# A change to a kernel

A Trainium2 kernel in raw Bass. Each change is traced through the code before it is run; then its result is given, and at the end why.

## The inputs

From the reference program:

~~~python
D_MODEL = 1024
BATCH = 1
SEQ = 512
DEPTH = 2
N_A_LAYERS = DEPTH // 2
N_B_LAYERS = DEPTH - N_A_LAYERS
D_FF = 2816
RWKV_HEAD = 64
RWKV_HEADS = D_MODEL // RWKV_HEAD
LORA_DECAY = 64
LORA_AAA = 64
LORA_GATE = 160
RWKV_LN_EPS = 64e-5
N_SHIFT_MIX = 6
DIFF_HEAD = 64
DIFF_HEADS = D_MODEL // (2 * DIFF_HEAD)
DIFF_V_HEAD = 2 * DIFF_HEAD
Q_BLOCK = 128
NORM_EPS = 1e-6
SUBLN_EPS = 1e-5
DEPTH_2 = 1
GRID_W = 64
CTX_LEN = 256
MLA_HEADS = 8
MLA_NOPE = 64
MLA_ROPE = 32
MLA_V = 64
Q_LORA = 256
KV_LORA = 128
MLA_WIDTH = MLA_HEADS * MLA_V
NA_HEADS = 8
NA_DIM = 64
NA_KR = 8
NA_KC = 16
NA_WIDTH = NA_HEADS * NA_DIM
ROPE_THETA = 10000.0
EPS = 1e-6
KV_SPLITS = (KV_LORA, MLA_ROPE, NA_WIDTH, NA_WIDTH)
Q_SPLITS = (Q_LORA, MLA_WIDTH, NA_WIDTH, NA_WIDTH, D_MODEL, D_MODEL)
KV_COLS = KV_LORA + MLA_ROPE + 2 * NA_WIDTH
IN_WIDTH = KV_COLS + Q_LORA + MLA_WIDTH + 2 * NA_WIDTH + 2 * D_MODEL
_drawn_inputs = setup_inputs
def setup_inputs(seed=0):
    out = dict(first_inputs(seed))
    for name, value in second_inputs(seed + 1).items():
        if name != "x":
            out[name + "_2"] = value
    return out
def setup_inputs(seed=0):
    import zlib
    import numpy as np
    out = dict(_drawn_inputs(seed))
    spreads = {}
    factors = {'ffn_norm': 3.217,
     'mix_norm': 4.511,
     'rwkv_w1': 8.0,
     'rwkv_w2': 8.0,
     'rwkv_a0': 4.823,
     'rwkv_k_k': 64.0,
     'rwkv_k_a': 8.0,
     'rwkv_ln_g': 53.89,
     'rwkv_ln_b': 50.595,
     'kv_norm': 6.767,
     'k_norm': 8.0,
     'diff_q_norm': 8.0,
     'diff_subln': 64.0,
     'ctx_2': 7.004,
     'c_ctx_2': 2.956,
     'b_mod_2': 8.0,
     'norm_g_2': 8.0,
     'g_cq_2': 8.0,
     'w_uq_2': 6.849,
     'g_ckv_2': 8.0,
     'rpb_2': 64.0}
    for name, (base, spread) in spreads.items():
        noise = np.random.default_rng([zlib.crc32(name.encode()), seed]).standard_normal(out[name].shape)
        drawn = base * np.exp(spread * noise) if base else spread * noise
        out[name] = __import__('jax').numpy.asarray(drawn.astype(out[name].dtype))
    for name, factor in factors.items():
        out[name] = (out[name] * factor).astype(out[name].dtype)
    return out
~~~

## The kernel

This version passes the check below. Parts that the changes do not touch are left out, as marked.

~~~python
import math
from contextlib import ExitStack
import numpy as np
import concourse.bass as bass
from concourse import mybir
F32 = mybir.dt.float32
F32R = mybir.dt.float32r
ALU = mybir.AluOpType
ACT = mybir.ActivationFunctionType
AX_X = mybir.AxisListType.X
P = 128
C = 1024
# ... lines 13 to 22 left out
MLA_HEADS, NOPE, ROPE, MLA_V = 8, 64, 32, 64
QK = NOPE + ROPE
# ... lines 25 to 32 left out
MISC_BANK, TURNING = 7, 7
# ... lines 34 to 49 left out
    def at(self, key):
        return self.sem, self.count[key]
    def by(self, key):
        self.made += self.step
        assert self.count[key] == self.made, (key, self.count[key], self.made)
        return self.sem, self.step
    def last(self):
        return self.sem, self.total
class Steps:
    def __init__(self, sem):
        self.sem, self.made = sem, 0
    def by(self):
        self.made += 1
        return self.sem, 1
    def now(self):
        return self.sem, self.made
# ... lines 66 to 80 left out
def program(nc, I, K, out):
    with ExitStack() as ctx:
        def sb(name, shape, dt=F32, on=None):
            return (on or ctx).enter_context(nc.sbuf_tensor(name, shape, dt))
        def signal(name, keys=(), step=1):
            return Signal(ctx.enter_context(nc.semaphore(name)), keys, step)
# ... lines 87 to 117 left out
        span, at = {}, 0
        for n, w in (("ckv", 128), ("kr", 32), ("kb", 512), ("vb", 512), ("cq", 256), ("za", 512),
# ... lines 120 to 150 left out
        layer["cq"] = dense(w_in2, c0=span["cq"][0], c1=span["cq"][1])
        layer["uq"] = dense(w_uq, step=4 * QK)
# ... lines 153 to 169 left out
        jobs, block_jobs, emptied = [], {}, {}
# ... lines 171 to 177 left out
        def add_jobs(stage, bi, by, n, extras=0, paired=False, width=T):
# ... lines 179 to 196 left out
        def add_dense(stage, by, n=None, **kw):
# ... lines 198 to 486 left out
        add_dense("cq", "act")
        for i in range(2):
            squared.expect(("cq", i))
        column_plan("cq")
        operand_plan("cq", 2)
        add_dense("uq", "act", n=4)
        close("uq")
        ATTN_ORDER = woven(MLA_HEADS, 5 * TB, LANES, False)
# ... lines 495 to 548 left out
        rope_in, window_in = signal("rope_in", ("cos", "sin", "swap"), 16), signal("window_in", [0], 16)
# ... lines 550 to 554 left out
        ps = ctx.enter_context(nc.psum_tensor("banks", [P, 8, T], F32))
# ... lines 556 to 562 left out
        attn_sums = {name: sb(f"{name}_sums", [P, MLA_HEADS, TB]) for name in ("mla", "na")}
# ... lines 564 to 649 left out
        with ExitStack() as ph:
            with ExitStack() as ph2:
                mod_tmp = sb("mod_tmp", [P, 3, T], on=ph2)
            o_mla = sb("mla_out", [P, MLA_HEADS // 2, T], on=ph)
            with ExitStack() as ph2:
                ka = sb("mla_keys", [QK, MLA_HEADS, KEYS], on=ph2)
                qa = sb("mla_queries", [QK, MLA_HEADS, T], on=ph2)
                va = sb("mla_values", [P, KEY_TILES, MLA_HEADS * MLA_V], on=ph2)
                with ExitStack() as ph3:
                    cosm = sb("cosines", [QK, T], on=ph3)
                    sinm = sb("sines", [QK, T], on=ph3)
                    small = sb("mla_tmp", [P, 2, T], on=ph3)
                    ckv = sb("ckv_hi", [P, 1, T], F32R, on=ph3), sb("ckv_lo", [P, 1, T], F32R, on=ph3)
                    cckv = sb("cckv_hi", [P, 1, CTX], F32R, on=ph3), sb("cckv_lo", [P, 1, CTX], F32R, on=ph3)
                    cq = sb("cq_hi", [P, 2, T], F32R, on=ph3), sb("cq_lo", [P, 2, T], F32R, on=ph3)
                    swap = sb("swap", [QK, QK], on=ph3)
# ... lines 666 to 681 left out
                gtmp = sb("gated_tmp", [P, 2, T], on=ph2)
        with ExitStack() as ph:
            normed = sb("normed", [P, KC, T], on=ph)
            o_rows = sb("out_rows", [P, TB, C], on=ph)
        f32 = lambda a: a.bitcast(F32)
        joined = lambda a: a.rearrange("p q t -> p (q t)")
        chunks = lambda a: a.rearrange("p (c t) -> p c t", t=CHUNK)
        blocks = lambda a: a.rearrange("p (b t) -> p b t", t=P)
        heads_ = lambda a: a.rearrange("p (q n) -> p q n", n=HEAD)
        two_ident = op[1][:, 2, 0:P]
        LAM_INIT = 0.8 - 0.6 * math.exp(-0.3 * 1)
        def mix_at(n, k):
            if n in ("w1", "r"):
                return rkv[0][:, k]
# ... lines 696 to 701 stand in the diff
                    self.t = [x[:, 4 * lane + i // 2, (i % 2) * HT:(i % 2 + 1) * HT] for i in range(8)]
                    self.ar, self.bt, self.kt = ar_[:, lane], bk_[:, lane, 0], bk_[:, lane, 1]
                    self.av, self.w, self.mq, self.nq = av_[:, lane], blocks(op_raw[:, 0, 4 * lane]), mq_[:, lane], nq_[:, lane]
                    self.bn, self.kn, self.vn = (nat_[:, lane, i] for i in range(3))
                    self.inv, self.inv_t, self.xm, self.mh = (blocks(op[0][:, 4 * lane + i]) for i in range(4))
                    self.ml = blocks(m_lo[:, lane])
                else:
                    first, second = third[:, 0], third[:, 1]
                    paired = lambda a: a.rearrange("p (q a t) -> p q a t", a=2, t=P)
                    self.t = [first[:, i * HT:(i + 1) * HT] for i in range(8)]
                    self.mq, self.nq = paired(first[:, 8 * HT:12 * HT]), paired(second[:, 0:4 * HT])
                    self.ar = paired(second[:, 4 * HT:6 * HT])
                    self.bt, self.kt = second[:, 6 * HT:7 * HT], second[:, 7 * HT:8 * HT]
                    self.av, self.w = blocks(second[:, 8 * HT:10 * HT]), blocks(second[:, 10 * HT:12 * HT])
# ... lines 716 to 722 left out
                                                           self.mq[:, :, 0, :])
                self.sm = stat[:, lane]
                self.last = chunks(self.t[2])[:, :, CHUNK - 1:CHUNK]
        wkv_ready, carry_clear = signal("wkv_constants", [0]), signal("carry_clear", [0])
        rcol_turned, rcol_ready = signal("rstd_turned", [0]), signal("rstd_column_ready", [0])
        lam_sum, lam_dots = signal("lambda_spread", [0]), signal("lambda_dots", ["read", "dots"])
        lam_exp, lam_ready = signal("lambda_exp", [0]), signal("lambda_ready", [0])
        sc_ready = signal("silu_c_ready", [0])
        ctx_turned, ctx_kept = signal("ctx_turned_pe", range(KC)), signal("ctx_kept", range(KC))
        normed_ctx = signal("ctx_normed", range(KC))
        normed_x = signal("x_normed", range(KC))
        mod_ready = signal("mod_ready", [0])
        kr_swapped, kr_sin = signal("rope_key_swapped", [0]), signal("rope_key_sin", [0])
# ... lines 736 to 742 stand in the diff
        def pe_program(pe):
            def fence(stage):
                for sem, value in ends[stage]:
                    pe.wait_ge(sem, value)
            def dense_pass(stage, operand, ready, natural=False, spans=None, extra=None, extra_ready=None, hook=None):
                for bi, ids in enumerate(layer[stage]):
                    width, made = units[ids[0]]["width"], block_jobs[stage, bi]
                    for ui, uid in enumerate(ids):
                        u = units[uid]
                        pe.wait_ge(*weights_lo.at(uid))
                        for j in made:
                            job = jobs[j]
                            c0, m = spans[job["i"]] if spans else (job["i"] * P, P)
# ... lines 756 to 786 left out
            def rms_pass(name, fed, free, tiles=KC, w=T):
                pe.wait_ge(*summed.at((fed, tiles - 1)))
                pe.wait_ge(*free)
                nc.tensor.matmul(ps[:, MISC_BANK, 0:w], ones[:, :], sq_sum[:, 0:w], start=True,
                                 stop=True).then_inc(*rms_sum.by(name))
            def column_sums(name, parts, free):
                c = 0
                pe.wait_ge(*free)
                for sources, w in parts:
                    for tb in range(w // P):
                        for i, src in enumerate(sources):
                            mm = nc.tensor.matmul(ps[:, MISC_BANK, c:c + 1], src[:, tb * P:(tb + 1) * P], ones[:, 0:1],
# ... lines 799 to 801 left out
            def spread(part, c, w=T):
                for tb in range(w // P):
                    mm = nc.tensor.matmul(ps[:, MISC_BANK, tb * P:(tb + 1) * P],
# ... lines 805 to 816 left out
            def head_sums(kind, i, free):
                pe.wait_ge(*head_sq.at((kind, i)))
                pe.wait_ge(*free)
                nc.tensor.matmul(ps[:, MISC_BANK], headsum[:, :], sq[:, i % 2], start=True,
# ... lines 821 to 824 left out
            for i in range(2):
                mm = nc.tensor.transpose(ps[:, MISC_BANK, i * P:(i + 1) * P], packs[:, i], ident[:, :])
# ... lines 827 to 833 left out
                    mm = nc.tensor.transpose(ps[:, jobs[job]["bank"], tb * P:(tb + 1) * P],
                                             x_rows[:, tb, k * P:(k + 1) * P], ident[:, :])
# ... lines 836 to 854 left out
                            mm = nc.tensor.matmul(ps[p0:p0 + c1 - c0, job["bank"]], ring_raw[:, u["ring"], kk, c0:c1],
                                                  mix_at(n, k), start=k == 0, stop=k == KC - 1)
# ... lines 857 to 861 left out
            def between(kind, n, k):
                if kind == "turn":
                    pe.wait_ge(*fill_act.at(("row", n)))
                    for j in range(4):
                        mm = nc.tensor.transpose(ps[:, MISC_BANK, 2 * j:2 * j + 2], row[0:2, j * P:(j + 1) * P], ident[0:2, 0:2])
                    mm.then_inc(*fill_pe.by(("turn", n, 0)))
                elif kind == "mod":
# ... lines 869 to 873 left out
                    mm = nc.tensor.matmul(ps[0:2, MISC_BANK], sc[:, k], ring_raw[:, units[uid]["ring"], k % 2, :],
# ... lines 875 to 877 left out
                else:
# ... lines 879 to 887 left out
                    mm = nc.tensor.matmul(ps[:, MISC_BANK], joined(ring_raw[:, units[uid]["ring"]])[:, k * P:(k + 1) * P],
# ... lines 889 to 900 left out
                def at(event):
                    return m, half, event
# ... lines 903 to 1079 left out
            def first_keys(bi, ui):
                if bi == 0 and ui == 2:
                    rms_pass("kv", "ffn01", rms_root.at("ffn01"))
                    pe.wait_ge(*rms_ready.at("kv"))
                    for tb in range(TB):
                        mm = nc.tensor.matmul(ps[:, MISC_BANK, tb:tb + 1], rstd[0:1, tb * P:(tb + 1) * P], ones[0:1, 0:1],
# ... lines 1086 to 1095 left out
            def first_queries(bi, ui):
                if bi == 0 and ui == 2:
                    rms_pass("q", "ffn10", head_root.at(("k", 7)))
                elif bi == 0 and ui == 3:
                    pe.wait_ge(*lam_in.at(0))
                    pe.wait_ge(*rms_root.at("q"))
                    nc.tensor.matmul(ps[:, MISC_BANK, 0:256], ones[0:1, :], lam[0:1, 0:256], start=True,
# ... lines 1103 to 1107 left out
            def head_columns(i):
# ... lines 1109 to 1111 left out
                for tb in range(TB):
                    c = ((i - HEAD_TAIL) * TB + tb) * 2
                    mm = nc.tensor.matmul(ps[:, MISC_BANK, c:c + 2], sq[:, i % 2, tb * P:(tb + 1) * P],
# ... lines 1115 to 1125 left out
                        mm = nc.tensor.matmul(ps[e * HEAD:(e + 1) * HEAD, jobs[job]["bank"], tb * P:(tb + 1) * P],
                                              head_cols[:, i, tb, e:e + 1].broadcast_to([P, HEAD]), ident[:, :],
                                              start=True, stop=True)
# ... lines 1129 to 1165 left out
            def turn_ctx(bi):
                if 1 <= bi <= 4:
# ... lines 1168 to 1172 left out
                    for k in (2 * bi - 2, 2 * bi - 1):
                        for tb in range(CTX // P):
                            mm = nc.tensor.transpose(ps[:, MISC_BANK, k % 2 * CTX + tb * P:k % 2 * CTX + (tb + 1) * P],
# ... lines 1176 to 1185 left out
            dense_pass("ckv", op, lambda k: op_lo.at(("h", k)), spans=[(0, P), (NOPE, QK)],
# ... lines 1187 to 1192 left out
            pe.wait_ge(*latent_normed.at("ckv"))
# ... lines 1194 to 1196 left out
            pe.wait_ge(*latent_normed.at("cckv"))
            nc.tensor.matmul(ps[0:QK, MISC_BANK], swap[NOPE:QK, :], ka[NOPE:QK, 0, 0:T], start=True,
                             stop=True).then_inc(*kr_swapped.by(0))
            dense_pass("uk", ckv, lambda k: op_lo.at(("ckv", k)), extra=cckv,
                       extra_ready=lambda k: op_lo.at(("cckv", k)))
            dense_pass("uv", ckv, lambda k: op_lo.at(("ckv", k)), natural=True, extra=cckv,
                       extra_ready=lambda k: op_lo.at(("cckv", k)))
            dense_pass("cq", op, lambda k: op_lo.at(("h", k)))
            for i in range(2):
                pe.wait_ge(*squared.at(("cq", i)))
            column_sums("cq", [((sq[:, 0], sq[:, 1]), T)], kr_sin.at(0))
            pe.wait_ge(*rms_inv.at("cq"))
            spread("cq", 0)
            def swaps(bi, ui):
# ... lines 1211 to 1218 stand in the diff
                probs_, turned_ = probs[name]
                for hd, lane, s in ATTN_ORDER:
                    A, B = 2 * lane, 2 * lane + 1
                    flat = ps[:, A:B + 1].rearrange("p a b -> p (a b)")
                    tb, s = divmod(s, 5)
                    if s == 0:
                        if lane % 2 == 0 and tb:
                            pe.wait_ge(*lane_dve[lane].at((name, "o", hd, tb - 1)))
                        elif lane % 2 == 0 and hd >= LANES:
                            pe.wait_ge(*lane_dve[lane].at((name, "o", hd - LANES, TB - 1)))
                        lhs, rhs, rhs_ctx = scores(hd, tb)
                        nc.tensor.matmul(ps[:, A], lhs, rhs, start=True, stop=True)
                        nc.tensor.matmul(ps[:, B, 0:CTX], lhs, rhs_ctx, start=True,
# ... lines 1232 to 1247 left out
            fence("uq")
            pe.wait_ge(*q_done.at(MLA_HEADS - 1))
            pe.wait_ge(*kr_spread.at(0))
            attention("mla", lambda hd, tb: (qa[:, hd, tb * P:(tb + 1) * P], ka[:, hd, 0:T], ka[:, hd, T:KEYS]),
# ... lines 1252 to 1272 left out
                            mm = nc.tensor.matmul(ps[e * HEAD:(e + 1) * HEAD, jobs[job]["bank"], tb * P:(tb + 1) * P],
                                                  attn_sums[name][:, 2 * k + e, tb:tb + 1].broadcast_to([P, HEAD]),
                                                  ident[:, :], start=True, stop=True)
# ... lines 1276 to 1280 left out
            column_sums("final", [((sq_sum,), T)], q_sin.at(MLA_HEADS - 1))
# ... lines 1282 to 1289 left out
                    mm = nc.tensor.transpose(ps[:, jobs[job]["bank"], tb * P:(tb + 1) * P],
                                             normed[:, k, tb * P:(tb + 1) * P], ident[:, :])
                mm.then_inc(*out_turned.by(k))
        def act_program(act):
# ... lines 1294 to 1327 left out
            def root(name, dst, free=None, channels=C, w=T):
# ... lines 1329 to 1331 left out
                nc.scalar.activation(dst, ps[:, MISC_BANK, 0:w], ACT.Sqrt, bias=eps[:, EPS_NORM:EPS_NORM + 1],
                                     scale=1.0 / channels).then_inc(*rms_root.by(name))
            def root_columns(name, n=TB, channels=C):
                act.wait_ge(*rms_sum.at(name))
                nc.scalar.activation(rcols[:, 0:n], ps[:, MISC_BANK, 0:n], ACT.Sqrt, bias=eps[:, EPS_NORM:EPS_NORM + 1],
# ... lines 1337 to 1377 left out
            def head_sqrt(kind, i, free):
# ... lines 1379 to 1381 left out
                nc.scalar.activation(kv_tmp[:, :], ps[:, MISC_BANK], ACT.Sqrt, bias=eps[:, EPS_NORM:EPS_NORM + 1],
# ... lines 1383 to 1419 left out
            for place, (lane, m, half, step) in enumerate(WKV_ORDER):
                for kind, n in FILL_ACT.get(place, ()):
                    act.wait_ge(*fill_pe.at(("mod" if kind == "row" else kind, n, KC - 1)))
                    if kind == "r":
                        if n >= 2:
                            act.wait_ge(*done_in(lane_dve, n - 2, 1, "bonus0"))
                        nc.scalar.activation(op_raw[:, 1, n % 2], ps[:, MISC_BANK], ACT.Copy).then_inc(*fill_act.by(("r", n)))
                    elif kind == "v":
                        nc.scalar.activation(v_[:, n % 2], ps[:, MISC_BANK], ACT.Copy).then_inc(*fill_act.by(("v", n)))
                    else:
                        nc.scalar.activation(row[:, :], ps[0:2, MISC_BANK], ACT.Copy).then_inc(*fill_act.by(("row", n)))
# ... lines 1431 to 1435 left out
                def at(event):
                    return m, half, event
# ... lines 1438 to 1560 left out
            nc.scalar.activation(head_cols.rearrange("p i t e -> p (i t e)"),
                                 ps[:, MISC_BANK, 0:2 * TB * (KC - HEAD_TAIL)], ACT.Sqrt,
# ... lines 1563 to 1621 left out
            square("ckv", 0, small[:, 0], emptied_at(block_jobs["ckv", 0][0]), summed.at(("ffn11", KC - 1)))
            square("ckv", 1, o_mla[:, 2, 0:CTX], emptied_at(block_jobs["ckv", 0][2]), None, w=CTX)
            root_columns("ckv", TB + CTX // P, channels=P)
            put_hi("ckv", 0, ckv[0][:, 0], small[:, 0], latent_normed.at("ckv"), scale=vec("g_ckv_2"))
            put_hi("cckv", 0, cckv[0][:, 0], o_mla[:, 2, 0:CTX], latent_normed.at("cckv"), scale=vec("g_ckv_2"))
# ... lines 1627 to 1640 left out
            convert_all("cq")
            act.wait_ge(*kr_done.at("x"))
            act.wait_ge(*op_lo.at(("cckv", 0)))
            for i, job in enumerate(block_jobs["cq", 0]):
                act.wait_ge(*done_at("cq", 0, i))
                nc.scalar.activation(o_mla[:, i], ps[:, jobs[job]["bank"]], ACT.Copy).then_inc(*evac_a.by(job))
            for i in range(2):
                square("cq", i, o_mla[:, i], emptied_at(block_jobs["cq", 0][i]), rms_sum.at("ckv"))
            root_columns("cq", channels=2 * P)
            for i in range(2):
                put_hi("cq", i, cq[0][:, i], o_mla[:, i], latent_normed.at(("cq", i)), scale=vec("g_cq_2", i))
            for bi, ids in enumerate(layer["uq"]):
                for uid in ids:
                    convert(uid)
                for i, job in enumerate(block_jobs["uq", bi]):
                    act.wait_ge(*done_at("uq", bi, i))
                    nc.scalar.activation(qa[:, 4 * bi + i], ps[0:QK, jobs[job]["bank"]], ACT.Copy).then_inc(*evac_a.by(job))
# ... lines 1658 to 1671 left out
            fence("uq")
            act.wait_ge(*q_done.at(MLA_HEADS - 1))
            attention("mla", QK ** -0.5)
# ... lines 1675 to 1717 left out
            for bi, ids in enumerate(layer["w_out"]):
                for uid in ids:
                    convert(uid)
                for k in range(4 * bi, 4 * bi + 4):
                    square("w_out", k, x[:, k], ready_at("w_out", k), rms_sum.at("cq"))
# ... lines 1723 to 1730 left out
        def dve_program(dve):
# ... lines 1732 to 1751 left out
            def add_square(name, k, free=None, w=T):
# ... lines 1753 to 1757 left out
                else:
                    dve.wait_ge(*summed.at((name, k - 1)))
                    nc.vector.tensor_tensor(sq_sum[:, 0:w], sq_sum[:, 0:w], sq[:, k % 2, 0:w],
                                            ALU.add).then_inc(*summed.by((name, k)))
# ... lines 1762 to 1777 left out
            def ffn(name, rms_name, fed, x_before, new_root=True, side=None):
                for part, (f0, f1) in enumerate(FFN_PARTS):
# ... lines 1780 to 1789 left out
                            nc.vector.tensor_tensor(tmp[:, (2 * bi + i % 2) % 3, i // 2], ps[:, jobs[job]["bank"]],
                                                    rstd[:, :], ALU.mult).then_inc(*evac_d.by(job))
# ... lines 1792 to 1804 left out
                    for bi, ids in enumerate(layer[name, "down", part]):
                        for uid in ids:
                            convert(uid)
                        for i, job in enumerate(block_jobs[(name, "down", part), bi]):
# ... lines 1809 to 1815 left out
                            nc.vector.scalar_tensor_tensor(out=x[:, k], in0=ps[:, jobs[job]["bank"]], scalar=0.5,
                                                           in1=x[:, k], op0=ALU.mult,
                                                           op1=ALU.add).then_inc(*evac_d.by(job))
# ... lines 1819 to 1824 left out
            def head_scale(kind, i, dst, gain_):
                dve.wait_ge(*head_root.at((kind, i)))
                nc.vector.reciprocal(kv_tmp[:, :], kv_tmp[:, :]).then_inc(*dve_own.by())
                dve.wait_ge(*dve_own.now())
# ... lines 1829 to 1832 left out
            nc.vector.tensor_copy(vecs[:, :], ps[:, MISC_BANK, 0:2 * P]).then_inc(*vectors_ready.by(0))
# ... lines 1834 to 1841 left out
                nc.vector.tensor_copy(x[:, k], ps[:, jobs[job]["bank"]]).then_inc(*evac_d.by(job))
# ... lines 1843 to 1848 left out
            nc.vector.memset(h[:, :, 0:1], 0.0).then_inc(*dve_own.by())
            dve.wait_ge(*rms_spread.at("mix"))
            def mix(n, which, k):
                if n == "k":
                    dve.wait_ge(*ready_at(("ffn00", "down", 1), k))
                    nc.vector.scalar_tensor_tensor(out=h[:, k, 1:T + 1], in0=x[:, k], scalar=vec("mix_norm", k),
                                                   in1=ps[:, MISC_BANK], op0=ALU.mult, op1=ALU.mult).then_inc(*dve_own.by())
                    dve.wait_ge(*dve_own.now())
                    nc.vector.tensor_tensor(dx[:, k], h[:, k, 0:T], h[:, k, 1:T + 1],
                                            ALU.subtract).then_inc(*dve_own.by())
                    dve.wait_ge(*dve_own.now())
# ... lines 1860 to 1865 left out
                nc.vector.scalar_tensor_tensor(out=mix_at(n, k), in0=dx[:, k], scalar=vec("rwkv_mu", which * KC + k),
                                               in1=h[:, k, 1:T + 1], op0=ALU.mult,
                                               op1=ALU.add).then_inc(*mixed_made.by((n, k)))
# ... lines 1869 to 1893 left out
            for place, (lane, m, half, step) in enumerate(WKV_ORDER):
                for kind, i in FILL_DVE.get(place, ()):
                    n = 4 * i
                    dve.wait_ge(*fill_pe.at(("turn", i, 0)))
                    nc.vector.tensor_tensor(mod[:, n:n + 4, :], ps[:, MISC_BANK, 0:8].rearrange("p (i j) -> p i j", j=2),
                                            vecs[:, nb + n:nb + n + 4].unsqueeze(2).broadcast_to([P, 4, 2]),
                                            ALU.add).then_inc(*fill_dve.by(("mod", i)))
# ... lines 1901 to 1906 left out
                def at(event):
                    return m, half, event
# ... lines 1909 to 1917 left out
                elif step == "decay":
# ... lines 1919 to 1921 left out
                    nc.vector.tensor_tensor_scan(L.t[1], run[:, :], lw_t, 0.0, ALU.mult,
                                                 ALU.add).then_inc(*by_dve.by(at("cs")))
# ... lines 1924 to 1931 left out
                elif step == "keys":
                    dve.wait_ge(*done_in(lane_act, m, 0, "a"))
                    nc.vector.tensor_scalar(L.t[4], a_t, -1.0, vec("rwkv_k_a", m), ALU.add,
                                            ALU.mult).then_inc(*by_dve.by(at("am")))
                    dve.wait_ge(*by_dve.at(at("am")))
                    nc.vector.scalar_tensor_tensor(out=L.t[4], in0=L.t[4], scalar=1.0, in1=L.k, op0=ALU.add,
# ... lines 1938 to 1973 left out
                elif step == "refine":
                    dve.wait_ge(*by_pe.at(at("rx")))
                    nc.vector.scalar_tensor_tensor(out=L.xm, in0=blocks(ps[:, bank("rx")]), scalar=-1.0,
                                                   in1=f32(two_ident).unsqueeze(1).broadcast_to([P, 4, P]), op0=ALU.mult,
                                                   op1=ALU.add).then_inc(*by_dve.by(at("rx")))
# ... lines 1979 to 1984 left out
                elif step == "gh":
# ... lines 1986 to 1989 left out
                    for j in range(2):
                        dve.wait_ge(*by_pe.at(at(f"gh{j}")))
                        for e in range(2):
# ... lines 1993 to 1996 left out
                            nc.vector.tensor_tensor(gv, pv[:, 0], gv, ALU.add)
                            last = nc.vector.tensor_copy(hv, pv[:, 1])
                        last.then_inc(*by_dve.by(at(f"gh{j}")))
                elif step == "z":
                    dve.wait_ge(*by_pe.at(at("z")))
                    nc.vector.tensor_tensor(blocks(L.t[3]), blocks(ps[:, bank("z"), 0:HT]), L.ar[:, :, 1, :],
                                            ALU.add).then_inc(*by_dve.by(at("z")))
# ... lines 2004 to 2006 left out
                elif step[0] == "s":
# ... lines 2008 to 2012 left out
                    nc.vector.tensor_tensor(dst, ps[:, bank(f"s{c}"), 0:P], L.hbd[:, c],
                                            ALU.add).then_inc(*by_dve.by(at(f"s{c}")))
                elif step == "out":
                    b = bank("out")
                    dve.wait_ge(*by_pe.at(at("out")))
                    nc.vector.tensor_reduce(sm[:, 0:4], heads_(ps[:, b, 0:HT]), AX_X,
                                            ALU.add).then_inc(*by_dve.by(at("sum")))
# ... lines 2020 to 2023 left out
                    nc.vector.tensor_tensor(heads_(L.t[1]), heads_(ps[:, b, 0:HT]),
                                            sm[:, 4:8].unsqueeze(2).broadcast_to([P, 4, HEAD]),
                                            ALU.add).then_inc(*by_dve.by(at("yc")))
                elif step == "var":
                    dve.wait_ge(*by_act.at(at("var")))
                    nc.vector.tensor_reduce(sm[:, 0:4], heads_(L.t[2]), AX_X, ALU.add).then_inc(*by_dve.by(at("vsum")))
# ... lines 2030 to 2035 left out
                elif step == "y":
                    dve.wait_ge(*by_act.at(at("yl")))
                    nc.vector.tensor_tensor(L.t[5], L.t[5], L.t[6], ALU.add).then_inc(*by_dve.by(at("y1")))
# ... lines 2039 to 2042 left out
            nc.vector.scalar_tensor_tensor(out=gain[:, :, :], in0=mod[:, KC:2 * KC, :], scalar=1.0,
                                           in1=vecs[:, ng:ng + KC].unsqueeze(2).broadcast_to([P, KC, 2]),
                                           op0=ALU.add, op1=ALU.mult).then_inc(*mod_ready.by(0))
# ... lines 2046 to 2048 left out
            def add_and_feed(stage, name, gain, k0, x_before, free):
                for bi, ids in enumerate(layer[stage]):
                    for ui, uid in enumerate(ids):
                        convert(uid)
                        if uid == ids[-1]:
                            for i, job in enumerate(block_jobs[stage, bi]):
# ... lines 2055 to 2058 left out
                                nc.vector.tensor_tensor(x[:, k], ps[:, jobs[job]["bank"]], x[:, k],
                                                        ALU.add).then_inc(*evac_d.by(job))
# ... lines 2061 to 2073 left out
            for bi, ids in enumerate(layer["keys"]):
                for ui, uid in enumerate(ids):
                    convert(uid)
                    if bi == 0 and ui == 2:
                        inverse("kv", rstd[:, :])
                        dve.wait_ge(*rcol_turned.at(0))
                        nc.vector.tensor_copy(rcol[:, :], ps[:, MISC_BANK, 0:TB]).then_inc(*rcol_ready.by(0))
# ... lines 2081 to 2086 left out
                    nc.vector.tensor_tensor(kT[:, 4 * bi + i], ps[:, jobs[job]["bank"]], rstd[:, :],
                                            ALU.mult).then_inc(*evac_d.by(job))
# ... lines 2089 to 2097 left out
                                nc.vector.tensor_scalar(V[:, i, bi * T:(bi + 1) * T], ps[:, jobs[job]["bank"]],
                                                        rcol[:, i:i + 1], None, ALU.mult).then_inc(*evac_d.by(job))
# ... lines 2100 to 2105 left out
                                nc.vector.tensor_scalar(V[:, i, bi * T:(bi + 1) * T], ps[:, jobs[job]["bank"]],
                                                        rcol[:, i:i + 1], None, ALU.mult).then_inc(*evac_d.by(job))
# ... lines 2108 to 2114 left out
            nc.vector.tensor_scalar(subln[:, :], vec("diff_subln"), 1.0 - LAM_INIT, None, ALU.mult).then_inc(*dve_own.by())
            for h_ in range(DIFF_HEADS):
                nc.vector.tensor_scalar(q_gain[:, h_:h_ + 1], vec("diff_q_norm"), 1.0 / slope(h_), None,
                                        ALU.mult).then_inc(*dve_own.by())
            for bi, ids in enumerate(layer["q"]):
                for ui, uid in enumerate(ids):
# ... lines 2121 to 2123 left out
                    elif bi == 0 and ui == 3:
                        dve.wait_ge(*lam_sum.at(0))
                        nc.vector.tensor_copy(lam[:, 0:256], ps[:, MISC_BANK, 0:256]).then_inc(*lam_dots.by("read"))
# ... lines 2127 to 2130 left out
                        mul.then_inc(*dve_own.by())
                        dve.wait_ge(*dve_own.now())
                        for j in range(2):
                            dots = nc.vector.tensor_reduce(lam[:, 256 + j:257 + j], lam[:, 128 * j:128 * j + 64], AX_X,
                                                           ALU.add)
                        dots.then_inc(*lam_dots.by("dots"))
                    elif bi == 1 and ui:
                        if ui == 1:
                            dve.wait_ge(*dve_own.now())
# ... lines 2140 to 2144 left out
                    nc.vector.tensor_tensor(q[:, 4 * bi + i], ps[:, jobs[job]["bank"]], rstd[:, :],
                                            ALU.mult).then_inc(*evac_d.by(job))
# ... lines 2147 to 2156 left out
            nc.vector.tensor_tensor(lam[:, 260:261], lam[:, 259:260], lam[:, 258:259], ALU.subtract).then_inc(*dve_own.by())
            dve.wait_ge(*dve_own.now())
            nc.vector.tensor_scalar(lam[:, 261:262], lam[:, 260:261], -LAM_INIT, None, ALU.add).then_inc(*lam_ready.by(0))
# ... lines 2160 to 2162 left out
            for h_, lane, s in DIFF_ORDER:
# ... lines 2164 to 2166 left out
                if tb < TB and s == 0:
                    for c, b in ((0, A), (1, B)):
                        dve.wait_ge(*lane_pe[lane].at(("s", h_, tb, c)))
                        nc.vector.tensor_tensor_reduce(
                            out=S[:, lane, c, 0:n], in0=ps[:, b, 0:n], in1=dist[:, (TB - 1 - tb) * P:T],
                            scale=-0.125 * slope(h_), scalar=3.0e38, op0=ALU.add, op1=ALU.min,
                            accum_out=sm[:, 2 + c:3 + c]).then_inc(*own.by(("bias", h_, tb, c)))
                elif tb < TB and s == 2:
                    dve.wait_ge(*lane_act[lane].at(("exp", h_, tb, 1)))
                    nc.vector.reciprocal(sm[:, 6:8], sm[:, 4:6]).then_inc(*dve_own.by())
                    dve.wait_ge(*dve_own.now())
                    nc.vector.tensor_tensor(sm[:, 8:9], sm[:, 7:8], lam[:, 261:262], ALU.mult)
                    nc.vector.tensor_scalar(S[:, lane, 0, 0:n], S[:, lane, 0, 0:n], sm[:, 6:7], None,
                                            ALU.mult).then_inc(*dve_own.by())
                    dve.wait_ge(*dve_own.now())
                    nc.vector.scalar_tensor_tensor(out=S[:, lane, 0, 0:n], in0=S[:, lane, 1, 0:n], scalar=sm[:, 8:9],
                                                   in1=S[:, lane, 0, 0:n], op0=ALU.mult,
                                                   op1=ALU.add).then_inc(*own.by(("p", h_, tb)))
# ... lines 2185 to 2200 left out
            def put_shifted_lo(name, k, pair, src, shift):
                hi, lo = pair
                dve.wait_ge(*op_hi.at((name, k)))
                nc.vector.scalar_tensor_tensor(out=lo[:, k], in0=src, scalar=shift, in1=f32(hi[:, k]), op0=ALU.add,
                                               op1=ALU.subtract).then_inc(*op_lo.by((name, k)))
            def ctx_side(part, bi):
                if part == 0 and 1 <= bi <= 4:
                    for k in (2 * bi - 2, 2 * bi - 1):
                        dve.wait_ge(*ctx_turned.at(2 * bi - 1))
                        nc.vector.tensor_copy(cT[:, k], ps[:, MISC_BANK, k % 2 * CTX:(k % 2 + 1) * CTX]).then_inc(*ctx_kept.by(k))
# ... lines 2211 to 2230 left out
            for k in range(KC):
                if k >= 3:
                    dve.wait_ge(*op_lo.at(("h", k - 3)))
                nc.vector.scalar_tensor_tensor(out=mod_tmp[:, k % 3], in0=x[:, k], scalar=gain[:, k, 0:1],
                                               in1=ps[:, MISC_BANK], op0=ALU.mult, op1=ALU.mult).then_inc(*normed_x.by(k))
# ... lines 2236 to 2239 left out
            rows = slice(NOPE, QK)
            made_ = block_jobs["ckv", 0]
            for job, dst in zip(made_, (small[:, 0], ka[rows, 0, 0:T], o_mla[:, 2, 0:CTX], ka[rows, 0, T:KEYS])):
                p, w, j = slice(0, P) if jobs[job]["i"] == 0 else rows, dst.shape[1], jobs[job]
                dve.wait_ge(*filled(job))
                nc.vector.tensor_copy(dst, ps[p, j["bank"], j["col"]:j["col"] + w]).then_inc(*evac_d.by(job))
            inverse_columns("ckv", TB + CTX // P)
            dve.wait_ge(*rms_spread.at("ckv"))
            nc.vector.tensor_tensor(small[:, 0], small[:, 0], ps[:, MISC_BANK], ALU.mult).then_inc(*latent_normed.by("ckv"))
            dve.wait_ge(*rms_spread.at("cckv"))
            nc.vector.tensor_tensor(o_mla[:, 2, 0:CTX], o_mla[:, 2, 0:CTX], ps[:, MISC_BANK, 0:CTX],
                                    ALU.mult).then_inc(*latent_normed.by("cckv"))
            dve.wait_ge(*latent_normed.at("ckv"))
            put_lo("ckv", 0, (ckv[0][:, 0], ckv[1][:, 0]), small[:, 0], vec("g_ckv_2"))
            dve.wait_ge(*latent_normed.at("cckv"))
# ... lines 2255 to 2257 left out
            nc.vector.tensor_tensor(o_mla[rows, 1, :], ps[rows, MISC_BANK], sinm[rows, :], ALU.mult).then_inc(*kr_sin.by(0))
            nc.vector.tensor_tensor(ka[rows, 0, 0:T], ka[rows, 0, 0:T], cosm[rows, :], ALU.mult).then_inc(*dve_own.by())
            dve.wait_ge(*dve_own.now())
            dve.wait_ge(*kr_sin.at(0))
            nc.vector.tensor_tensor(ka[rows, 0, 0:T], ka[rows, 0, 0:T], o_mla[rows, 1, :],
                                    ALU.add).then_inc(*kr_done.by("x"))
            for ids in layer["uk"]:
                convert(ids[0])
            convert_all("uv")
            convert_all("cq")
            inverse_columns("cq")
            dve.wait_ge(*rms_spread.at("cq"))
            for i in range(2):
                nc.vector.tensor_tensor(o_mla[:, i], o_mla[:, i], ps[:, MISC_BANK], ALU.mult).then_inc(*latent_normed.by(("cq", i)))
# ... lines 2272 to 2288 stand in the diff
                    A, B, sm, own = 2 * lane, 2 * lane + 1, attn_small[:, lane], lane_dve[lane]
                    flat = ps[:, A:B + 1].rearrange("p a b -> p (a b)")
                    tb, s = divmod(s, 5)
                    if s == 0 and name == "na":
                        e0 = NA_KR - 2 - 2 * tb
                        dve.wait_ge(*lane_pe[lane].at((name, "s", hd, tb)))
                        if tb == 0:
                            dve.wait_ge(*bias_masked.at(hd))
                        nc.vector.tensor_reduce(sm[:, 0:1], ps[:, B, 0:CTX], AX_X, ALU.min).then_inc(*dve_own.by())
                        dve.wait_ge(*dve_own.now())
                        nc.vector.tensor_tensor_reduce(out=ps[:, A], in0=ps[:, A],
                                                       in1=bias[:, lane, e0:e0 + NA_KR, :].rearrange("p e c -> p (e c)"),
                                                       scale=-1.0, scalar=sm[:, 0:1], op0=ALU.add, op1=ALU.min,
                                                       accum_out=sm[:, 1:2]).then_inc(*own.by((name, "bias", hd, tb)))
                    elif s == 1 and name == "mla":
                        dve.wait_ge(*lane_pe[lane].at((name, "s", hd, tb)))
                        nc.vector.tensor_reduce(sm[:, 0:1], flat[:, 0:KEYS], AX_X, ALU.max).then_inc(*dve_own.by())
                        dve.wait_ge(*dve_own.now())
# ... lines 2307 to 2318 left out
            fence("uq")
            attention("mla", o_mla, QK ** -0.5)
# ... lines 2321 to 2328 left out
            for z, o_all in (("a", o_mla), ("b", o_na)):
                convert_all("z" + z)
                for k, job in enumerate(block_jobs["turn_z" + z, 0]):
# ... lines 2332 to 2334 left out
                    nc.vector.tensor_tensor(gtmp[:, k % 2], o_all[:, k], z_[:, k], ALU.mult).then_inc(*dve_own.by())
                    dve.wait_ge(*dve_own.now())
                    dve.wait_ge(*gate_spread.at((z, k)))
                    nc.vector.tensor_tensor(gtmp[:, k % 2], gtmp[:, k % 2], ps[:, jobs[job]["bank"]],
                                            ALU.mult).then_inc(*evac_d.by(job))
                    put_lo("gated_" + z, k, (gated[0][:, k], gated[1][:, k]), gtmp[:, k % 2])
                convert_all("g" + z)
                for bi, ids in enumerate(layer["w_o" + z]):
                    for uid in ids:
                        convert(uid)
                    for i, job in enumerate(block_jobs["w_o" + z, bi]):
# ... lines 2346 to 2349 left out
                            nc.vector.tensor_tensor(y_[:, k], ps[:, jobs[job]["bank"]], g_[:, k],
                                                    ALU.mult).then_inc(*evac_d.by(job))
                        else:
                            nc.vector.tensor_tensor(g_[:, k], ps[:, jobs[job]["bank"]], g_[:, k],
                                                    ALU.mult).then_inc(*evac_d.by(job))
                            dve.wait_ge(*ready_at("w_ob", k))
                            nc.vector.tensor_tensor(y_[:, k], y_[:, k], g_[:, k], ALU.add).then_inc(*yy_made.by(k))
# ... lines 2357 to 2359 left out
            for bi, ids in enumerate(layer["w_out"]):
                for uid in ids:
                    convert(uid)
                for i, job in enumerate(block_jobs["w_out", bi]):
                    k = 4 * bi + i
                    dve.wait_ge(*done_at("w_out", bi, i))
                    nc.vector.scalar_tensor_tensor(out=x[:, k], in0=ps[:, jobs[job]["bank"]],
                                                   scalar=mod[:, 2 * KC + k, 0:1], in1=x[:, k], op0=ALU.mult,
                                                   op1=ALU.add).then_inc(*evac_d.by(job))
                    if k:
                        add_square("w_out", k - 1, rms_sum.at("cq"))
            add_square("w_out", KC - 1, rms_sum.at("cq"))
            inverse_columns("final")
            dve.wait_ge(*rms_spread.at("final"))
            for k in range(KC):
                nc.vector.scalar_tensor_tensor(out=normed[:, k], in0=x[:, k], scalar=vec("final_g_2", k),
                                               in1=ps[:, MISC_BANK], op0=ALU.mult, op1=ALU.mult).then_inc(*final_made.by(k))
# ... lines 2377 to 2382 left out
        def pool_program(pool):
# ... lines 2384 to 2395 left out
            for lane, m, half, step in WKV_ORDER:
                L = Lane(lane, m, half)
                by_act, by_dve, by_pool = lane_act[lane], lane_dve[lane], lane_pool[lane]
                def at(event):
                    return m, half, event
                if step == "pairs":
# ... lines 2402 to 2409 left out
                    nc.gpsimd.tensor_tensor(L.mq[:, :, 0, :], L.mq[:, :, 0, :], i4, ALU.add).then_inc(*by_pool.by(at("mi")))
                    pool.wait_ge(*by_dve.at(at("sd1")))
                    nc.gpsimd.tensor_tensor(L.inv, f32(L.inv), i4, ALU.add).then_inc(*by_pool.by(at("inv")))
# ... lines 2413 to 2415 left out
                elif step == "full":
                    pool.wait_ge(*by_dve.at(at("nv")))
                    nc.gpsimd.tensor_tensor(L.gbd, ident[:, :].unsqueeze(1).broadcast_to([P, 4, P]),
                                            L.last.broadcast_to([P, 4, P]), ALU.mult).then_inc(*by_pool.by(at("g")))
                elif step == "w":
                    pool.wait_ge(*by_act.at(at("w")))
                    nc.gpsimd.memset(L.hbd, 0.0).then_inc(*by_pool.by(at("clear")))
                elif step == "z" and half:
                    pool.wait_ge(*done_in(lane_dve, m, 0, "s3"))
                    nc.gpsimd.tensor_copy(L.sbd[:, 0], carry[:, m % 2]).then_inc(*by_pool.by(at("sb0")))
            rows = slice(NOPE, QK)
            pool.wait_ge(*kr_done.at("x"))
            pool.wait_ge(*emptied_at(block_jobs["ckv", 0][3]))
# ... lines 2429 to 2434 stand in the diff
                pool.wait_ge(*bias_in[s].at((hd, 1)))
                nc.gpsimd.tensor_tensor(bias[:, s], bias[:, s], wmask[:, :].unsqueeze(1).broadcast_to([P, NA_OFF, GRID_W]),
                                        ALU.add).then_inc(*bias_masked.by(hd))
        def sp_program(sp):
            sent = [0]
            def weights(upto):
                while sent[0] < min(len(units), upto):
                    i = sent[0]
                    u = units[i]
                    sent[0] += 1
                    if i >= RAW:
                        was = units[i - RAW]
                        if was["direct"]:
                            sp.wait_ge(*direct_done[i - RAW])
# ... lines 2449 to 2521 left out
            for dst, n in ((cosm, "cos"), (sinm, "sin"), (swap, "swap")):
                nc.sync.dma_start(dst[:, :], K[n]).then_inc(*rope_in.by(n))
            weights(through("uq") + AHEAD)
# ... lines 2525 to 2559 left out
def tables():
# ... lines 2561 to 2576 left out
    cos, sin = np.ones((QK, T), np.float32), np.zeros((QK, T), np.float32)
    swap = np.zeros((QK, QK), np.float32)
    tok = np.arange(T)
    for part, pos in enumerate((tok // GRID_W, tok % GRID_W)):
# ... lines 2581 to 2585 left out
        for c in range(half):
            swap[base + half + c, base + c] = -1.0
            swap[base + c, base + half + c] = 1.0
    t.update(cos=cos, sin=sin, swap=swap)
# ... lines 2590 to 2626 left out
~~~

## The check

Each version is built for the chip and then run in the instruction-level simulator with its race detector on. The run must end, and the outputs must be finite and agree with the reference within bounds. A version can fail by a data race, a semaphore race, a deadlock, NaN or inf, wrong values, a read of memory that it has not written, or a refusal by the build. The simulator fills memory that was never written with NaN and refuses most reads of bytes that still belong to an earlier tile.

## Change 1, to the kernel above

~~~diff
--- before.py
+++ after.py
@@ -696,6 +696,8 @@
             return rkv[2][:, k] if n in ("a1", "v") else mixed[:, k % 4]
         def slope(h):
             return 8.0 * 2.0 ** (-(h + 1))
+        def swap_bank(hd):
+            return jobs[block_jobs["uq", hd // 4][hd % 4]]["bank"] if hd else MISC_BANK
         class Lane:
             def __init__(self, lane, m, half):
                 if lane < 2:
@@ -736,7 +738,7 @@
         kr_done, kr_spread = signal("rope_key_done", ["x"]), signal("rope_keys_spread", [0])
         latent_normed = signal("latent_normed", ["ckv", "cckv", ("cq", 0), ("cq", 1)])
         q_swapped, q_sin = signal("rope_q_swapped", range(MLA_HEADS)), signal("rope_q_sin", range(MLA_HEADS))
-        q_done = signal("rope_q_done", range(MLA_HEADS))
+        q_done, q_cos = signal("rope_q_done", range(MLA_HEADS)), signal("rope_q_cos", range(MLA_HEADS))
         yy_made = signal("y_made", range(KC))
         final_made = signal("final_normed", range(KC))
         act_own, dve_own, pool_own = steps("act_own"), steps("dve_own"), steps("pool_own")
@@ -1211,8 +1213,9 @@
                 for i in range(4):
                     hd = 4 * bi + i
                     pe.wait_ge(*emptied_at(block_jobs["uq", bi][i]))
-                    pe.wait_ge(*(q_sin.at(hd - 1) if hd else latent_normed.at(("cq", 1))))
-                    nc.tensor.matmul(ps[0:QK, MISC_BANK], swap[:, :], qa[:, hd], start=True,
+                    if hd == 0:
+                        pe.wait_ge(*latent_normed.at(("cq", 1)))
+                    nc.tensor.matmul(ps[0:QK, swap_bank(hd)], swap[:, :], qa[:, hd], start=True,
                                      stop=True).then_inc(*q_swapped.by(hd))
             dense_pass("uq", cq, lambda k: op_lo.at(("cq", k)), spans=[(i * QK, QK) for i in range(4)], hook=swaps)
             def attention(name, scores, value, prev_ready):
@@ -2272,17 +2275,20 @@
             for i in range(2):
                 dve.wait_ge(*latent_normed.at(("cq", i)))
                 put_lo("cq", i, (cq[0][:, i], cq[1][:, i]), o_mla[:, i], vec("g_cq_2", i))
+            def turn_queries(hd):
+                dve.wait_ge(*q_cos.at(hd))
+                dve.wait_ge(*q_sin.at(hd))
+                nc.vector.tensor_tensor(qa[:, hd], qa[:, hd], small[0:QK, hd % 2], ALU.add).then_inc(*q_done.by(hd))
             for bi, ids in enumerate(layer["uq"]):
                 for uid in ids:
                     convert(uid)
                 for hd in range(4 * bi, 4 * bi + 4):
-                    s = small[0:QK, hd % 2]
                     dve.wait_ge(*q_swapped.at(hd))
-                    nc.vector.tensor_tensor(s, ps[0:QK, MISC_BANK], sinm[:, :], ALU.mult).then_inc(*q_sin.by(hd))
-                    nc.vector.tensor_tensor(qa[:, hd], qa[:, hd], cosm[:, :], ALU.mult).then_inc(*dve_own.by())
-                    dve.wait_ge(*dve_own.now())
-                    dve.wait_ge(*q_sin.at(hd))
-                    nc.vector.tensor_tensor(qa[:, hd], qa[:, hd], s, ALU.add).then_inc(*q_done.by(hd))
+                    nc.vector.tensor_tensor(small[0:QK, hd % 2], ps[0:QK, swap_bank(hd)], sinm[:, :],
+                                            ALU.mult).then_inc(*q_sin.by(hd))
+                    if hd:
+                        turn_queries(hd - 1)
+            turn_queries(MLA_HEADS - 1)
             def attention(name, o_all, scale):
                 turned_ = probs[name][1]
                 for hd, lane, s in ATTN_ORDER:
@@ -2429,6 +2435,11 @@
             for hd in range(1, MLA_HEADS):
                 last = nc.gpsimd.tensor_copy(ka[rows, hd, :], ka[rows, 0, :])
             last.then_inc(*kr_spread.by(0))
+            for hd in range(MLA_HEADS):
+                pool.wait_ge(*(q_cos.at(hd - 1) if hd else kr_spread.at(0)))
+                pool.wait_ge(*q_swapped.at(hd))
+                nc.gpsimd.tensor_tensor(qa[:, hd], qa[:, hd], cosm[:, :], ALU.mult).then_inc(*q_cos.by(hd))
+            pool.wait_ge(*q_cos.at(MLA_HEADS - 1))
             pool.wait_ge(*window_in.at(0))
             for hd in range(NA_HEADS):
                 s = hd % LANES
~~~

### Trace

1. The hunks in order.
- `swap_bank(hd)`: MISC_BANK for head 0, otherwise the bank of that head's "uq" job.
- `q_cos`: a new signal over 8 heads.
- `swaps`: the matmul target moves to `swap_bank(hd)`; the wait on `q_sin.at(hd - 1)` is removed, and the wait on `latent_normed` stays for head 0.
- Vector: `turn_queries(hd)` adds the sine half one head late; the cosine product and its `dve_own` wait leave this queue.
- GpSimd: eight in-place products `qa[:, hd] * cosm`, placed between the key copies and the window masks.

2. Could a swap overwrite a projection that has not been read? Before the swap of head hd stands `pe.wait_ge(*emptied_at(block_jobs["uq", bi][i]))`. ScalarE performs that evacuation with `activation(qa[:, 4 * bi + i], ps[0:QK, jobs[job]["bank"]], ACT.Copy)`, which increments `evac_a`. The swap therefore starts after its bank has been read and `qa[:, hd]` written, and this hazard is closed for every head.

3. Could a later projection take the bank while VectorE still has to read the swap? A later job's usual wait covers the ScalarE copy, not the sine product. `MISC_BANK, TURNING = 7, 7` gives seven turning banks, 0 to 6, and "uq" has eight jobs in two blocks of four. If head 0 has bank b, heads 1 to 6 have b+1 to b+6 modulo 7, and head 7 returns to b. Only heads 0 and 7 share a bank, and `if hd else MISC_BANK` puts head 0's swap in bank 7. Heads 1 to 7 then hold seven distinct banks, with no "uq" job behind any of their swaps. The allocation lines of `add_jobs` are left out; the printed constant agrees with this rotation.

4. Next, bank use after the projections. PE executes `fence("uq")`, `pe.wait_ge(*q_done.at(MLA_HEADS - 1))` and the `kr_spread` wait before attention writes its banks. `q_done` reaches 8 only after `turn_queries(7)`, which waits on `q_sin.at(7)`. VectorE made the sine products in order, so all eight PSUM reads precede the eighth `q_done`. For MISC, the "cq" spread is read before head 0's swap through `latent_normed.at(("cq", 1))`; head 0 is its only swap. Removing the `q_sin` wait exposes no later swap in MISC.

5. Operand rules: the output is `[96, 512]` fp32, 2048 bytes per partition, one bank, with both operands starting at partition 0 as before. GpSimd reads and writes only SBUF (`qa`, `cosm`), each `[96, 512]`. The Trainium skill's PSUM page denies GpSimd any PSUM access, and the PSUM operand stays in VectorE's sine product. No tensor allocation was added.

6. Does GpSimd multiply `qa[:, hd]` too early? For heads 0, 4 and 7 the chain is alike: ScalarE writes `qa`, PE waits for its evacuation and reads it in the swap, the matmul's completion increments `q_swapped`, and GpSimd waits on `q_swapped.at(hd)`. Both the write and the PE read are finished. VectorE's add waits on `q_cos.at(hd)` and increments `q_done`. Every pair of accesses to `qa` has a wait between them.

7. `cosm` is filled by the `rope_in` DMA. The new GpSimd reads come after `pool.wait_ge(*kr_done.at("x"))`. That signal belongs to VectorE's key addition, issued after the product with `cosm[rows, :]` and the wait for its completion. The passing key rotation already consumes the loaded cosines, so its signal carries DMA completion on. At the other end, `q_done` 8 includes `q_cos` 8; a reuse gated by `q_done` also covers GpSimd's last read. Left-out lines hold the other waits on reuse.

8. Progress at the first trips. VectorE does sine 0, sine 1, then add 0 after GpSimd's cosine 0. GpSimd needs `kr_spread` 1 and `q_swapped` 1, neither of which needs a query add. PE's swaps no longer need a sine result. At the middle, VectorE does sine 3 and add 2, makes its `convert` call for block 1's unit, then waits for swap 4. PE needs block 1's converted unit and ScalarE's evacuations, not add 3. At the end come sine 7, add 6, add 7. GpSimd's window masks follow its eighth product and are needed by the later "na" attention, not by these swaps. No cycle appears.

9. Do the two slots of `small` hold? Sine 0 writes slot 0, sine 1 slot 1, add 0 reads slot 0, sine 2 rewrites slot 0. At the end add 5 reads slot 1 and sine 7 rewrites it. The wait on `q_swapped` between them does not order the add's read, so the question is a write after a read on one VectorE queue. In the old order a wait on the intervening cosine product stood between the two uses; the new order makes them adjacent.

10. The Trainium skill's VectorE page says the next operation starts after the pipeline empties, but that an operation that is not held starts earlier and that the drain is not a visibility fence for a read after a write. Here the direction is opposite: the older add consumes slot 0, and the newer sine replaces it. The PSUM page calls this queue strict FIFO. Both operations stream the same `[96, 512]` pattern upward, so element j is consumed by the add before the later sine can produce element j. Neither fp32 `tensor_tensor` has a two-port mode that would split the order. The stale-read case does not apply; a checker that demands a semaphore even here remains the residual risk.

11. Read after write on the slots: add hd waits on `q_sin.at(hd)`, so sine data has landed. Values remain `q * cos + swap(q) * sin`, since the swap precedes the cosine overwrite. The signal counts run 1 to 8 in head order on one engine each, and GpSimd's wait on the previous `q_cos` orders its chain.

12. The riskiest access is sine hd+1 rewriting the slot add hd-1 just read; VectorE's in-order queue, with identical streaming order, closes it. The bank reuse closes by head 0 staying in MISC and by `q_done.at(MLA_HEADS - 1)`. The forecast is a pass, with a same-engine race report as the main alternative.

Verdict before the run: it passes the check (chance of passing: 66 in 100).

### Result

The version failed with a data race.

~~~text
RaceCondition: Single-core race (core 0)
WRITE(mla_tmp) without proper synchronization with prior op READ(mla_tmp) which is DVE instruction #2191, but this WRITE is only synchronized with DVE instructions through #2189.
Prior Instruction I-9658 : DVE TensorTensor wait:S[rope_q_sin]>=1 out=[dt.float32@mla_queries_set:[[4096, 96], [1, 512]]] in=[dt.float32@mla_queries_set:[[4096, 96], [1, 512]], dt.float32@mla_tmp_set:[[1024, 96], [1, 512]]] op=AluOpType.add  update:S[rope_q_done]++1
Current Instruction I-9660 : DVE TensorTensor wait:S[rope_q_swapped]>=3 out=[dt.float32@mla_tmp_set:[[1024, 96], [1, 512]]] in=[dt.float32@banks_set+512:[[4096, 96], [1, 512]], dt.float32@sines_set:[[512, 96], [1, 512]]] op=AluOpType.mult  update:S[rope_q_sin]++1
~~~

## Trying a fix

The prior READ, DVE #2191 (I-9658), waits for `rope_q_sin` 1: it is the add of head 0, reading slot 0 of `small`. The current WRITE, I-9660, waits for `rope_q_swapped` 3: it is sine 2, rewriting `small[0:QK, hd % 2]`. VectorE issues sine 0, sine 1, add 0, sine 2, and no wait there covers add 0; the checked order ends at #2189, which counting back makes sine 0. Step 10 named this pair but trusted queue order. Moving the add into `turn_queries(hd - 1)` set it off, because the old waits between add and reuse went with the cosine product. Each sine from head 2 on must wait for the add of head hd - 2, which `q_done` already signals. One wait in the loop mends both slots for heads 2 to 7 and keeps the late add.

~~~diff
--- before.py
+++ after.py
@@ -2284,4 +2284,6 @@
                     convert(uid)
                 for hd in range(4 * bi, 4 * bi + 4):
+                    if hd >= 2:
+                        dve.wait_ge(*q_done.at(hd - 2))
                     dve.wait_ge(*q_swapped.at(hd))
                     nc.vector.tensor_tensor(small[0:QK, hd % 2], ps[0:QK, swap_bank(hd)], sinm[:, :],
~~~

Sine hd now starts only after `q_done` has reached hd - 1, so the add that read its slot has finished. That add stands earlier in the same queue and needs only sine and cosine hd - 2, so no cycle arises, and no count or allocation changes. Later `q_done` increments are issued after the wait. What weighs against it is a hidden second race: GpSimd's late reads of `cosm` or the swap banks against left-out reuse. A pass is likely. Chance of passing: 85 in 100.

The patched version passed the check.

The run confirms that a wait on the slot's last reader closes the reported race and that it hid no second fault the check can see; the patched version was not run on a chip. The patch cures the fault with a real completion order and keeps the late add and the GpSimd products. It gives up only starting a sine behind an unfinished add. The reuse of `small` in this loop has no other place to mend.

## Why change 1 failed

The message's rule decides the case: a VectorE write needs a wait or an explicit drain covering the earlier VectorE read of the same bytes; queue order does not count. In the passing kernel, head 1's `dve.wait_ge(*dve_own.now())` stood between the add of head 0 and the next write of its slot. The text of the try says that the old waits went with the cosine product, which is true of this one only. VectorE's wait on `q_sin.at(1)` also stood there and now comes after sine 2, and PE's wait on `q_sin.at(1)` before swap 2, which reached sine 2 through `q_swapped`, was removed by the `swaps` hunk. On a chip the two accesses probably fall in the right order even without the patch, as both instructions stream upward at 1× in a strict FIFO queue; this was not run.

The trace in hindsight. Step 10 went wrong, and step 12 carried it into the forecast. Step 9 had noted that "a wait on the intervening cosine product stood between the two uses". Step 10 then closed the pair with "strict FIFO" and "element j is consumed by the add before the later sine can produce element j". That answers what the datapath likely does, while the check asks whether a wait orders the two accesses; step 10 left a checker that demands a semaphore as only "the residual risk".

The printed code pointed the other way: the passing version waits on `dve_own.now()` or its own signal before dependent VectorE work. Step 12 kept the same-engine report only as the main alternative, and the patched version passes once that order is supplied.

Step 3's rotation agrees with `banks_set+512`, which is bank 1 for head 2 and would put heads 0 and 7 in bank 6. Step 8's order matches the message.

To carry over. When a change delays the read of a two-slot buffer or removes same-engine waits, check that a wait or, for a compute reader on the writer's own engine, an explicit drain before the next compute write of each slot covers that slot's last reader; a wait does so, for example, by the reader's own signal or, for a compute reader, by that of a later compute instruction in the reader's queue, as the cosine product's was in the passing kernel. Under this race detector, VectorE queue order alone does not order a write after a read.
